# Start-up of the first layer: input loads, first normalisation, and the software pipeline that feeds the opening projections

A Trainium2 kernel in Tile, reviewed for correctness before it was run.

## The reference

~~~python
import math
import jax
import jax.numpy as jnp
from jax import lax
import numpy as np
D_MODEL = 1024
BATCH = 1
SEQ = 512
DEPTH = 2
HEAD_DIM = 64
N_MIXERS = 4
HEADS_PER_MIXER = D_MODEL // (N_MIXERS * HEAD_DIM)
MIX_WIDTH = N_MIXERS * HEADS_PER_MIXER * HEAD_DIM
A_HEADS = HEADS_PER_MIXER
DILATED_BRANCHES = ((128, 1), (512, 4), (2048, 16))
B_Q_HEADS = HEADS_PER_MIXER
B_KV_HEADS = HEADS_PER_MIXER // 2
B_GROUP = B_Q_HEADS // B_KV_HEADS
B_RADIUS = 128
C_HEADS = HEADS_PER_MIXER
C_QK_DIM = HEAD_DIM // 2
C_V_DIM = HEAD_DIM
D_HEADS = HEADS_PER_MIXER
D_Q_RANK = 3 * D_MODEL // 8
D_KV_RANK = D_MODEL // 8
D_NOPE_DIM = HEAD_DIM
D_ROPE_DIM = HEAD_DIM // 2
D_V_DIM = HEAD_DIM
ROPE_THETA = 10000.0
N_ALIBI_HEADS = A_HEADS + B_Q_HEADS + C_HEADS
QUERY_BLOCK = 128
D_FF = ((8 * D_MODEL + 767) // 768) * 256
A_IN = 3 * A_HEADS * HEAD_DIM
B_IN = (B_Q_HEADS + 2 * B_KV_HEADS) * HEAD_DIM
C_IN = C_HEADS * (4 * C_QK_DIM + C_V_DIM)
D_IN = D_Q_RANK + D_KV_RANK + D_ROPE_DIM
IN_WIDTH = A_IN + B_IN + C_IN + D_IN
IN_SPLITS = (A_IN, A_IN + B_IN, A_IN + B_IN + C_IN)
RMS_EPS = 1e-6
NEG_INF = -1e30
LAMBDA_STD = 0.1
kernel_name = 'hybrid_parallel_head_group_encoder'
def _rms_norm(x, g, eps=RMS_EPS):
    xf = x.astype(jnp.float32)
    y = xf * lax.rsqrt(jnp.mean(xf * xf, axis=-1, keepdims=True) + eps)
    return (y * g.astype(jnp.float32)).astype(x.dtype)
def _alibi_slopes():
    j = jnp.arange(1, N_ALIBI_HEADS + 1, dtype=jnp.float32)
    return jnp.exp2(-8.0 * j / N_ALIBI_HEADS)
def _rope_tables(pos):
    half = D_ROPE_DIM // 2
    inv = jnp.power(ROPE_THETA, -jnp.arange(half, dtype=jnp.float32) / half)
    ang = pos[..., None] * inv
    return jnp.cos(ang), jnp.sin(ang)
def _rope(x, cos, sin):
    half = x.shape[-1] // 2
    xf = x.astype(jnp.float32)
    x1, x2 = xf[..., :half], xf[..., half:]
    return jnp.concatenate([x1 * cos - x2 * sin, x1 * sin + x2 * cos], axis=-1).astype(x.dtype)
def _halo_blocks(a, axis, blk, nb):
    T = a.shape[axis]
    pad = [(0, 0)] * a.ndim
    pad[axis] = (blk, nb * blk - T + blk)
    ap = jnp.pad(a, pad)
    ap = ap.reshape(a.shape[:axis] + (nb + 2, blk) + a.shape[axis + 1:])
    prev = lax.slice_in_dim(ap, 0, nb, axis=axis)
    cur = lax.slice_in_dim(ap, 1, nb + 1, axis=axis)
    nxt = lax.slice_in_dim(ap, 2, nb + 2, axis=axis)
    return jnp.concatenate([prev, cur, nxt], axis=axis + 1)
def _banded_attention(q, k, v, pos, slope, radius, sink=None):
    bsz, G, R, T, Dk = q.shape
    W = radius
    nb = -(-T // W)
    qb = jnp.pad(q, ((0, 0), (0, 0), (0, 0), (0, nb * W - T), (0, 0))).reshape(bsz, G, R, nb, W, Dk)
    kb = _halo_blocks(k, 2, W, nb)
    vb = _halo_blocks(v, 2, W, nb)
    qp = jnp.pad(pos, ((0, 0), (0, nb * W - T))).reshape(bsz, nb, W)
    kp = _halo_blocks(pos, 1, W, nb)
    qi = jnp.arange(nb * W).reshape(nb, W)
    ki = (jnp.arange(nb)[:, None] - 1) * W + jnp.arange(3 * W)[None, :]
    valid = ((ki[:, None, :] >= 0) & (ki[:, None, :] < T)
             & (jnp.abs(qi[:, :, None] - ki[:, None, :]) <= radius))
    dist = jnp.abs(qp[:, :, :, None] - kp[:, :, None, :])
    s = jnp.einsum('bgrnqd,bgnkd->bgrnqk', qb, kb, preferred_element_type=jnp.float32)
    s = s - slope.astype(jnp.float32)[None, :, :, None, None, None] * dist[:, None, None]
    s = jnp.where(valid, s, NEG_INF)
    m = jnp.max(s, axis=-1)
    if sink is not None:
        sk = sink.astype(jnp.float32)[None, :, :, None, None]
        m = jnp.maximum(m, sk)
    p = jnp.exp(s - m[..., None])
    den = jnp.sum(p, axis=-1)
    if sink is not None:
        den = den + jnp.exp(sk - m)
    o = jnp.einsum('bgrnqk,bgnkd->bgrnqd', p.astype(v.dtype), vb,
                   preferred_element_type=jnp.float32) / den[..., None]
    lse = m + jnp.log(den)
    o = o.reshape(bsz, G, R, nb * W, -1)[:, :, :, :T]
    lse = lse.reshape(bsz, G, R, nb * W)[..., :T]
    return o, lse
def _dilated_mixture(q, k, v, pos, slopes):
    bsz, H, T, Dh = q.shape
    outs, lses = [], []
    for window, d in DILATED_BRANCHES:
        n = T // d
        def fold(a, d=d, n=n):
            return a.reshape(bsz, H, n, d, -1).transpose(0, 3, 1, 2, 4).reshape(bsz * d, H, n, a.shape[-1])
        pf = pos.reshape(bsz, n, d).transpose(0, 2, 1).reshape(bsz * d, n)
        o, lse = _banded_attention(fold(q)[:, :, None], fold(k), fold(v), pf,
                                   slopes[:, None], window // (2 * d))
        outs.append(o[:, :, 0].reshape(bsz, d, H, n, Dh).transpose(0, 2, 3, 1, 4).reshape(bsz, H, T, Dh))
        lses.append(lse[:, :, 0].reshape(bsz, d, H, n).transpose(0, 2, 3, 1).reshape(bsz, H, T))
    wts = jax.nn.softmax(jnp.stack(lses), axis=0)
    return jnp.einsum('ibht,ibhtd->bhtd', wts, jnp.stack(outs)).astype(q.dtype)
def _query_blocks(a):
    bsz, H, T, D = a.shape
    return a.reshape(bsz, H, T // QUERY_BLOCK, QUERY_BLOCK, D).transpose(2, 0, 1, 3, 4)
def _merge_query_blocks(o):
    nq, bsz, H, Q, D = o.shape
    return o.transpose(1, 2, 0, 3, 4).reshape(bsz, H, nq * Q, D)
def _diff_attention(q1, q2, k1, k2, v, pos, slopes, lam):
    bsz, H, T, _ = q1.shape
    pb = pos.reshape(bsz, T // QUERY_BLOCK, QUERY_BLOCK).transpose(1, 0, 2)
    def block(args):
        q1b, q2b, pq = args
        bias = -slopes[None, :, None, None] * jnp.abs(pq[:, None, :, None] - pos[:, None, None, :])
        a1 = jax.nn.softmax(jnp.einsum('bhqd,bhkd->bhqk', q1b, k1, preferred_element_type=jnp.float32) + bias, axis=-1)
        a2 = jax.nn.softmax(jnp.einsum('bhqd,bhkd->bhqk', q2b, k2, preferred_element_type=jnp.float32) + bias, axis=-1)
        return jnp.einsum('bhqk,bhkd->bhqd', (a1 - lam * a2).astype(v.dtype), v,
                          preferred_element_type=jnp.float32)
    return _merge_query_blocks(lax.map(block, (_query_blocks(q1), _query_blocks(q2), pb)))
def _mla_attention(q_nope, q_rope, k_nope, k_rope, v):
    def block(args):
        qn, qr = args
        s = (jnp.einsum('bhqd,bhkd->bhqk', qn, k_nope, preferred_element_type=jnp.float32)
             + jnp.einsum('bhqd,bkd->bhqk', qr, k_rope, preferred_element_type=jnp.float32))
        p = jax.nn.softmax(s, axis=-1)
        return jnp.einsum('bhqk,bhkd->bhqd', p.astype(v.dtype), v, preferred_element_type=jnp.float32)
    return _merge_query_blocks(lax.map(block, (_query_blocks(q_nope), _query_blocks(q_rope))))
def _hybrid_token_mixer(h, pos, cos, sin, layer, w_in, sink, lq1, lk1, lq2, lk2,
                        g_diff, g_q, g_kv, w_uq, w_ukv, w_out):
    bsz, T, _ = h.shape
    slopes = _alibi_slopes()
    sl_b = slopes[:B_Q_HEADS]
    sl_c = slopes[B_Q_HEADS:B_Q_HEADS + C_HEADS]
    sl_a = slopes[B_Q_HEADS + C_HEADS:]
    z = jnp.einsum('btd,de->bte', h, w_in)
    z_a, z_b, z_c, z_d = jnp.split(z, IN_SPLITS, axis=-1)
    qa, ka, va = [t.reshape(bsz, T, A_HEADS, HEAD_DIM).transpose(0, 2, 1, 3)
                  for t in jnp.split(z_a, 3, axis=-1)]
    o_a = _dilated_mixture(qa * HEAD_DIM ** -0.5, ka, va, pos, sl_a)
    o_a = o_a.transpose(0, 2, 1, 3).reshape(bsz, T, A_HEADS * HEAD_DIM)
    qb, kb, vb = jnp.split(z_b, (B_Q_HEADS * HEAD_DIM, (B_Q_HEADS + B_KV_HEADS) * HEAD_DIM), axis=-1)
    qb = qb.reshape(bsz, T, B_KV_HEADS, B_GROUP, HEAD_DIM).transpose(0, 2, 3, 1, 4) * HEAD_DIM ** -0.5
    kb = kb.reshape(bsz, T, B_KV_HEADS, HEAD_DIM).transpose(0, 2, 1, 3)
    vb = vb.reshape(bsz, T, B_KV_HEADS, HEAD_DIM).transpose(0, 2, 1, 3)
    o_b, _ = _banded_attention(qb, kb, vb, pos, sl_b.reshape(B_KV_HEADS, B_GROUP), B_RADIUS,
                               sink.reshape(B_KV_HEADS, B_GROUP))
    o_b = o_b.transpose(0, 3, 1, 2, 4).reshape(bsz, T, B_Q_HEADS * HEAD_DIM).astype(h.dtype)
    qc, kc, vc = jnp.split(z_c, (C_HEADS * 2 * C_QK_DIM, C_HEADS * 4 * C_QK_DIM), axis=-1)
    qc = qc.reshape(bsz, T, C_HEADS, 2, C_QK_DIM).transpose(3, 0, 2, 1, 4) * C_QK_DIM ** -0.5
    kc = kc.reshape(bsz, T, C_HEADS, 2, C_QK_DIM).transpose(3, 0, 2, 1, 4)
    vc = vc.reshape(bsz, T, C_HEADS, C_V_DIM).transpose(0, 2, 1, 3)
    lam_init = 0.8 - 0.6 * math.exp(-0.3 * layer)
    f32 = jnp.float32
    lam = (jnp.exp(jnp.sum(lq1.astype(f32) * lk1.astype(f32)))
           - jnp.exp(jnp.sum(lq2.astype(f32) * lk2.astype(f32))) + lam_init)
    o_c = _diff_attention(qc[0], qc[1], kc[0], kc[1], vc, pos, sl_c, lam)
    o_c = _rms_norm(o_c, g_diff) * (1.0 - lam_init)
    o_c = o_c.transpose(0, 2, 1, 3).reshape(bsz, T, C_HEADS * C_V_DIM).astype(h.dtype)
    cq, ckv, kr = jnp.split(z_d, (D_Q_RANK, D_Q_RANK + D_KV_RANK), axis=-1)
    qd = jnp.einsum('btr,re->bte', _rms_norm(cq, g_q), w_uq).reshape(bsz, T, D_HEADS, D_NOPE_DIM + D_ROPE_DIM)
    q_nope = qd[..., :D_NOPE_DIM]
    q_rope = _rope(qd[..., D_NOPE_DIM:], cos[:, :, None], sin[:, :, None])
    kv = jnp.einsum('btr,re->bte', _rms_norm(ckv, g_kv), w_ukv).reshape(bsz, T, D_HEADS, D_NOPE_DIM + D_V_DIM)
    k_nope, v_d = kv[..., :D_NOPE_DIM], kv[..., D_NOPE_DIM:]
    k_rope = _rope(kr, cos, sin)
    d_scale = (D_NOPE_DIM + D_ROPE_DIM) ** -0.5
    o_d = _mla_attention(q_nope.transpose(0, 2, 1, 3) * d_scale, q_rope.transpose(0, 2, 1, 3) * d_scale,
                         k_nope.transpose(0, 2, 1, 3), k_rope, v_d.transpose(0, 2, 1, 3))
    o_d = o_d.transpose(0, 2, 1, 3).reshape(bsz, T, D_HEADS * D_V_DIM).astype(h.dtype)
    mix = jnp.concatenate([o_a, o_b, o_c, o_d], axis=-1)
    return jnp.einsum('btm,md->btd', mix, w_out)
def _swiglu(h, w_gate_up, w_down):
    g, u = jnp.split(jnp.einsum('btd,df->btf', h, w_gate_up), 2, axis=-1)
    return jnp.einsum('btf,fd->btd', jax.nn.silu(g) * u, w_down)
def setup_inputs(seed: int = 0) -> dict:
    key = jax.random.key(seed)
    ks = jax.random.split(key, 23)
    L, D = DEPTH, D_MODEL
    f32 = jnp.float32
    def dense(k, shape, fan_in, gain=1.0):
        return gain * fan_in ** -0.5 * jax.random.normal(k, shape, f32)
    def norm_gain(k, n):
        return 1.0 + 0.05 * jax.random.normal(k, (L, n), f32)
    return {
        'x': jax.random.normal(ks[0], (BATCH, SEQ, D), f32),
        'c': jax.random.normal(ks[1], (BATCH, D), f32),
        'positions': (jax.random.randint(ks[2], (BATCH, 1), 0, SEQ, dtype=jnp.int32)
                      + jnp.arange(SEQ, dtype=jnp.int32)[None, :]),
        'w_ada': dense(ks[3], (L, D, 6 * D), D, 0.5),
        'b_ada': 0.01 * jax.random.normal(ks[4], (L, 6 * D), f32),
        'g_pre_mix': norm_gain(ks[5], D),
        'g_post_mix': norm_gain(ks[6], D),
        'w_in': dense(ks[7], (L, D, IN_WIDTH), D),
        'sink_logits': 0.5 * jax.random.normal(ks[8], (L, B_Q_HEADS), f32),
        'lam_q1': LAMBDA_STD * jax.random.normal(ks[9], (L, C_QK_DIM), f32),
        'lam_k1': LAMBDA_STD * jax.random.normal(ks[10], (L, C_QK_DIM), f32),
        'lam_q2': LAMBDA_STD * jax.random.normal(ks[11], (L, C_QK_DIM), f32),
        'lam_k2': LAMBDA_STD * jax.random.normal(ks[12], (L, C_QK_DIM), f32),
        'g_diff': norm_gain(ks[13], C_V_DIM),
        'g_mla_q': norm_gain(ks[14], D_Q_RANK),
        'g_mla_kv': norm_gain(ks[15], D_KV_RANK),
        'w_uq': dense(ks[16], (L, D_Q_RANK, D_HEADS * (D_NOPE_DIM + D_ROPE_DIM)), D_Q_RANK),
        'w_ukv': dense(ks[17], (L, D_KV_RANK, D_HEADS * (D_NOPE_DIM + D_V_DIM)), D_KV_RANK),
        'w_out': dense(ks[18], (L, MIX_WIDTH, D), MIX_WIDTH),
        'g_pre_ffn': norm_gain(ks[19], D),
        'g_post_ffn': norm_gain(ks[20], D),
        'w_gate_up': dense(ks[21], (L, D, 2 * D_FF), D),
        'w_down': dense(ks[22], (L, D_FF, D), D_FF),
    }
def reference(x, c, positions, w_ada, b_ada, g_pre_mix, g_post_mix, w_in, sink_logits,
              lam_q1, lam_k1, lam_q2, lam_k2, g_diff, g_mla_q, g_mla_kv, w_uq, w_ukv,
              w_out, g_pre_ffn, g_post_ffn, w_gate_up, w_down):
    pos = positions.astype(jnp.float32)
    cos, sin = _rope_tables(pos)
    c_act = jax.nn.silu(c)
    for layer in range(DEPTH):
        mod = jnp.einsum('bd,de->be', c_act, w_ada[layer]) + b_ada[layer]
        sh_m, sc_m, gt_m, sh_f, sc_f, gt_f = [m[:, None, :] for m in jnp.split(mod, 6, axis=-1)]
        h = _rms_norm(x, g_pre_mix[layer]) * (1.0 + sc_m) + sh_m
        mix = _hybrid_token_mixer(h, pos, cos, sin, layer, w_in[layer], sink_logits[layer],
                                  lam_q1[layer], lam_k1[layer], lam_q2[layer], lam_k2[layer],
                                  g_diff[layer], g_mla_q[layer], g_mla_kv[layer],
                                  w_uq[layer], w_ukv[layer], w_out[layer])
        x = x + gt_m * _rms_norm(mix, g_post_mix[layer])
        h = _rms_norm(x, g_pre_ffn[layer]) * (1.0 + sc_f) + sh_f
        x = x + gt_f * _rms_norm(_swiglu(h, w_gate_up[layer], w_down[layer]), g_post_ffn[layer])
    return x
_drawn_inputs = setup_inputs
def setup_inputs(seed=0):
    import zlib
    import numpy as np
    out = dict(_drawn_inputs(seed))
    spreads = {}
    factors = {'sink_logits': 28.072,
     'lam_q1': 8.0,
     'lam_k1': 8.0,
     'lam_q2': 2.669,
     'lam_k2': 3.662,
     'g_diff': 15.4,
     'g_mla_q': 8.0,
     'g_mla_kv': 8.0,
     'g_post_ffn': 2.863}
    for name, (base, spread) in spreads.items():
        noise = np.random.default_rng([zlib.crc32(name.encode()), seed]).standard_normal(out[name].shape)
        drawn = base * np.exp(spread * noise) if base else spread * noise
        out[name] = jnp.asarray(drawn.astype(out[name].dtype))
    for name, factor in factors.items():
        out[name] = (out[name] * factor).astype(out[name].dtype)
    return out
~~~

## The kernel before

This version passed the check below.

Parts that the change does not touch are left out, as marked.

~~~python
import math
from collections import deque
from contextlib import ExitStack
import numpy as np
import concourse.bass as bass
import concourse.tile as tile
from concourse import mybir
from concourse._compat import with_exitstack
from concourse.masks import make_identity
F32 = mybir.dt.float32
F32R = mybir.dt.float32r
BF16 = mybir.dt.bfloat16
I32 = mybir.dt.int32
A = mybir.AluOpType
AF = mybir.ActivationFunctionType
AX = mybir.AxisListType
L, D, T, FF = 2, 1024, 512, 2816
KC = D // 128
NT = T // 128
NF = FF // 128
EPS = 1e-6
NEG = -1e30
SLOPES = [2.0 ** (-8.0 * j / 12.0) for j in range(1, 13)]
SL_B, SL_C, SL_A = SLOPES[0:4], SLOPES[4:8], SLOPES[8:12]
D_SCALE = 96.0 ** -0.5
NB = 48
C_BADA, C_GPM, C_GQM, C_GPF, C_GQF = 0, 48, 56, 64, 72
C_GD, C_GQ, C_GKV, C_N = 80, 81, 84, 85
K_MA, K_MB, K_SM = 0, 4 * 896, 4 * 896 + 384
K_BLK, K_CQ, K_AQ, K_BQ, K_INV = 0, 2, 4, 6, 8
K_SMALL = 24
TILES_BIAS, TILES_PT = 3, 4
LENT = 4
EARLY = 6
SOFTMAX_FIRST = 40
ADA_TICKS = (4, 4, 4, 4, 2, 2, 4)
class Pool2:
    def __init__(self, tiles):
        self.full_free = deque(tiles)
        self.half_free = deque()
        self.home = {}
    def full(self):
        return self.full_free.popleft()
    def put(self, t):
        self.full_free.append(t)
    def half(self):
        if not self.half_free:
# ... lines 48 to 52 left out
        return self.half_free.popleft()
    def put_half(self, a):
        _, other, t = self.home[id(a)]
        for i, o in enumerate(self.half_free):
            if o is other:
                del self.half_free[i]
                del self.home[id(a)], self.home[id(other)]
                self.full_free.append(t)
                return
        self.half_free.append(a)
class Ring:
    def __init__(self, items):
        self.q = deque(items)
    def get(self):
        return self.q.popleft()
    def put(self, *xs):
        self.q.extend(xs)
def f(ap):
    return ap.bitcast(F32)
@with_exitstack
def hybrid_encoder(ctx: ExitStack, tc: tile.TileContext, x_in, c_in, pos_in, cols_in, rows_in, ktab_in, wada, wz, wst,
                   wva, wd2, wout, wgu, wdn, out):
    nc = tc.nc
    sb = ctx.enter_context(tc.tile_pool(name="sb", bufs=1))
    psp = ctx.enter_context(tc.tile_pool(name="psp", bufs=1, space=bass.MemoryType.PSUM))
    dr = ctx.enter_context(tc.tile_pool(name="dr", bufs=1, space=bass.MemoryType.DRAM))
    act, dve, pool, pe, sync = nc.scalar, nc.vector, nc.gpsimd, nc.tensor, nc.sync
    tags = {}
    def persist(name, shape, dt=F32):
        t = sb.tile(shape, dt, name=name)
        tags[id(t)] = name
        return t
    def retype(t, dt=F32):
        n = sb.tile([128, 1024], dt, name=tags[id(t)], tag=tags[id(t)])
        tags[id(n)] = tags[id(t)]
        return n
    bank = [psp.tile([128, 512], F32, name=f"bank{i}") for i in range(8)]
    hT = persist("hT", [128, 2, KC, T], F32R)
    W = Ring([persist(f"w{i}", [128, 1024], F32R) for i in range(8)])
    R = Pool2([persist(f"r{i}", [128, 1024], F32R) for i in range(NF)])
    RAW = Ring([persist(f"raw{i}", [128, 1024]) for i in range(4)])
    FS = Pool2([persist(f"f{i}", [128, 1024]) for i in range(8)])
    cact = persist("cact", [128, D])
    ident = persist("ident", [128, 128])
    kcst = persist("kcst", [128, K_SMALL])
    cols = persist("cols", [128, L, C_N])
    mod = persist("mod", [128, L, NB])
    rcol = persist("rcol", [128, 24])
    nsink = persist("nsink", [128, L * 4])
    nlam = persist("nlam", [128, L])
    pcol = persist("pcol", [128, NT])
    dcol = persist("dcol", [128, 16])
    ncol = persist("ncol", [128, 16])
    epst = persist("epst", [128, 1])
    one = persist("one", [128, 1])
    sml = persist("sml", [128, 128])
    state = {"s": 0}
    def small(n=1):
        s = state["s"]
        if s + n > 128:
            s = 0
        state["s"] = s + n
        return sml[:, s:s + n]
    x_mid = [dr.tile([T, D], F32, name=f"xmid{i}") for i in range(2 * L)]
    rows_d = [dr.tile([24, 128], F32, name=f"rowsd{i}") for i in range(2 * L)]
    tab_d = dr.tile([128, 6, T], F32, name="tabd")
    bias_d = dr.tile([128, 16, T], F32, name="biasd")
    rms_d = [dr.tile([24, 128], F32, name=f"rmsd{i}") for i in range(L)]
    den_d = [dr.tile([8, 128], F32, name=f"dend{i}") for i in range(6 * L)]
    tok_d = dr.tile([128, 256], F32, name="tokd")
    def dram_ap(t, offset, ap):
        a = t[:] if not isinstance(t, bass.AP) else t
        return bass.AP(tensor=a.tensor, offset=a.offset + offset, ap=ap)
    make_identity(nc, ident)
    dve.memset(epst[:], EPS)
    dve.memset(one[:], 1.0)
    sync.dma_start(cact[:], dram_ap(c_in, 0, [[0, 128], [1, D]]))
    todo = deque()
    def tick(n):
        for _ in range(n):
            if todo:
                todo.popleft()()
    def load_unit(src, w=1024, on_pool=False, tiles=None):
        raw = RAW.get()
        hi, lo = tiles or (W.get(), W.get())
        sync.dma_start(raw[:, :w], src)
        act.activation(hi[:, :w], raw[:, :w], AF.Copy)
        if on_pool:
            pool.tensor_tensor(lo[:, :w // 2], raw[:, :w // 2], f(hi[:, :w // 2]), A.subtract)
            dve.tensor_tensor(lo[:, w // 2:w], raw[:, w // 2:w], f(hi[:, w // 2:w]), A.subtract)
        else:
            dve.tensor_tensor(lo[:, :w], raw[:, :w], f(hi[:, :w]), A.subtract)
        RAW.put(raw)
        return hi, lo
    def free_unit(u):
        W.put(*u)
    def mm3(ps, a, b, start, stop):
        pe.matmul(ps, a[0], b[0], start=start, stop=False)
        pe.matmul(ps, a[0], b[1], start=False, stop=False)
        pe.matmul(ps, a[1], b[0], start=False, stop=stop)
    def hk(kc, lo, hi):
        return hT[:, 0, kc, lo:hi], hT[:, 1, kc, lo:hi]
    def gemm_z(ps, unit, lo=0, hi=T):
        for kc in range(KC):
            s = slice(kc * 128, kc * 128 + 128)
            mm3(ps[:, lo:hi], (unit[0][:, s], unit[1][:, s]), hk(kc, lo, hi), kc == 0, kc == KC - 1)
    def split(hi, lo, src):
        act.activation(hi, src, AF.Copy)
        dve.tensor_tensor(lo, src, f(hi), A.subtract)
    def ada_chunk(l, e):
        raw = RAW.get()
        sync.dma_start(raw[:], wada[l, e])
        dve.scalar_tensor_tensor(raw[:], raw[:], 1.0, cact[:], A.mult, A.mult, accum_out=mod[:, l, e:e + 1])
        RAW.put(raw)
    def col(l, c, n=8):
        return cols[:, l, c:c + n]
    def modcol(l, part):
        return mod[:, l, part * 8:part * 8 + 8]
    def add_bias(l, part):
        dve.tensor_tensor(modcol(l, part), modcol(l, part), col(l, C_BADA + part * 8), A.add)
    def make_rows(idx, ps, gate, pre):
        l, part, g = gate
        add_bias(l, part)
        dve.tensor_tensor(rcol[:, 0:8], modcol(l, part), col(l, g), A.mult)
        if pre:
            l, psc, psh, g = pre
            add_bias(l, psc)
            add_bias(l, psh)
            dve.scalar_tensor_tensor(rcol[:, 8:16], modcol(l, psc), 1.0, col(l, g), A.add, A.mult)
            dve.tensor_copy(rcol[:, 16:24], modcol(l, psh))
        n = 24 if pre else 8
        cols_to_rows(rcol[:, 0:n], n, rows_d[idx], ps)
    def rsqrt_col(ss, n):
        r = small()
        act.activation(r, ss, AF.Sqrt, bias=epst[:], scale=1.0 / n)
        dve.reciprocal(r, r)
        return r
    def rsqrt_cols(v, n):
        y, t = small(n), small(n)
        dve.tensor_scalar(y.bitcast(I32), v.bitcast(I32), -0.5, float(0x5F3759DF), A.mult, A.add)
        dve.tensor_scalar(v, v, -0.5, None, A.mult)
        for _ in range(4):
            dve.tensor_tensor(t, y, y, A.mult)
# ... lines 196 to 198 left out
    def cols_to_rows(c, n, d, ps):
        tmp = RAW.get()
        pe.transpose(ps[0:n, 0:128], c, ident[:])
        act.activation(tmp[0:n, 0:128], ps[0:n, 0:128], AF.Copy)
        sync.dma_start(d[0:n, :], tmp[0:n, 0:128])
        RAW.put(tmp)
    def boundary_start(idx, src, pre):
        st = {"idx": idx, "src": src, "pre": pre}
        names = ("G", "S", "H") if pre else ("G",)
        for i, nme in enumerate(names):
            st[nme] = FS.full()
            sync.dma_start(st[nme][:], dram_ap(rows_d[idx], i * D, [[0, 128], [1, D]]))
        st["scr"] = FS.half()
        st["junk"] = st["scr"][:, 0:256].bitcast(BF16)
        st["own"] = [FS.full() for _ in range(min(4, len(FS.full_free)))]
        st["raw"] = [RAW.get(), RAW.get()]
        st["ring"] = Ring(st["own"] + st["raw"] + ([cact] if idx else []))
        return st
    def boundary_end(st):
        for nme in ("G", "S", "H") if st["pre"] else ("G",):
            FS.put(st[nme])
        for t in st["own"]:
            FS.put(t)
        RAW.put(*st["raw"])
        FS.put_half(st["scr"])
    def boundary_tile(st, t, y, dst):
        xt, yt = st["ring"].get(), st["ring"].get()
        rows = slice(t * 128, t * 128 + 128)
        sync.dma_start(xt[:], st["src"][rows, :])
        ss = small(4)
        for e in range(2):
            h = slice(e * 512, e * 512 + 512)
            act.activation(st["junk"], y[e][:], AF.Square, accum_out=ss[:, e:e + 1])
            h = slice((1 - e) * 512, (1 - e) * 512 + 512)
            dve.tensor_tensor(yt[:, h], y[1 - e][:], st["G"][:, h], A.mult)
        s1 = small()
        dve.tensor_tensor(s1, ss[:, 0:1], ss[:, 1:2], A.add)
        r1 = rsqrt_col(s1, D)
        for e in range(2):
            h = slice(e * 512, e * 512 + 512)
            dve.scalar_tensor_tensor(xt[:, h], yt[:, h], r1, xt[:, h], A.mult, A.add)
            if not st["pre"] and t == NT - 1:
                sync.dma_start(dst[rows, h], xt[:, h])
            if st["pre"]:
                act.activation(st["junk"], xt[:, h], AF.Square, accum_out=ss[:, 2 + e:3 + e])
        if st["pre"] or t < NT - 1:
            sync.dma_start(dst[rows, :], xt[:])
        if st["pre"]:
            s2 = small()
            dve.tensor_tensor(s2, ss[:, 2:3], ss[:, 3:4], A.add)
            r2 = rsqrt_col(s2, D)
            for e in range(2):
                h = slice(e * 512, e * 512 + 512)
                dve.scalar_tensor_tensor(yt[:, h], xt[:, h], r2, st["S"][:, h], A.mult, A.mult)
                (pool, dve)[e].tensor_tensor(yt[:, h], yt[:, h], st["H"][:, h], A.add)
# ... lines 254 to 262 left out
    BS, BT, BO, BG = Ring(bank[0:2]), Ring(bank[2:4]), Ring(bank[6:8]), Ring(bank[4:6])
    env = {}
    def evac(ps, scale, lo=None):
        raw = RAW.get()
        hi = raw[:, 0:512].bitcast(F32R)
# ... lines 268 to 302 left out
    def fill_tile():
        fst["k"] += 1
        while fst["steps"] and fst["done"] < fst["n"] * fst["k"] / fst["tiles"]:
            fst["done"] += 1
            fst["steps"].popleft()()
    def z_steps(unit, use, cuts=4, done=None):
        st = {}
        def part(a, b):
# ... lines 311 to 348 left out
    def softmax(kind, l, h, i, S, w, ks):
        with tc.high_priority(offset=SOFTMAX_FIRST):
            P = env["P"].get()
# ... lines 352 to 372 left out
    def softmax_diff(l, h, i, qs, ks_):
        with tc.high_priority(offset=SOFTMAX_FIRST):
            PP = env["PP"].get()
            nm, r = small(2), small()
            den = (dcol[:, h * 4 + i:h * 4 + i + 1], small())
            for m in range(2):
                S = BS.get()
# ... lines 380 to 388 left out
    def attn_head(kind, l, h, score, vap):
        O = BO.get()
        for half in range(2):
# ... lines 392 to 394 left out
            for i in (2 * half, 2 * half + 1):
                a, b = key_range(kind, i)
                w, ks = (b - a) * 128, slice(a * 128, b * 128)
                if kind == "C":
                    PP = softmax_diff(l, h, i, *score)
                    P = PP[:, 0:512]
                else:
                    S = BS.get()
                    score(S, w, h, i, ks)
                    P = softmax(kind, l, h, i, S, w, ks)
# ... lines 405 to 428 left out
        return O
    def pair_out(O0, O1, m=None):
        m = FS.half() if m is None else m
        act.activation(m[0:64], O0[64:128], AF.Copy)
# ... lines 433 to 437 left out
    def store_mix(chunk, m, free=True):
        r = R.full()
        split(r[:, 0:512], r[:, 512:1024], m)
        if free:
            FS.put_half(m)
        env["mix"][chunk] = r
    def norm_steps(d, p, chunk, m):
        st = {}
        def rows():
# ... lines 447 to 452 left out
            for j in range(2):
                sync.dma_start(raw[j * 64:j * 64 + 64, 0:512], dram_ap(d, j * 512, [[0, 64], [1, 512]]))
            st["raw"] = raw
        def divide():
# ... lines 457 to 467 left out
    def tables():
        pr = retype(R.full())
        pi, pf = pr[:, 0:512], pr[:, 512:1024]
        sync.dma_start(pi.bitcast(I32), dram_ap(pos_in, 0, [[0, 128], [1, T]]))
        dve.tensor_copy(pf, pi.bitcast(I32))
        pc = small(2 * NT)
        sync.dma_start(pc[:, 0:NT].bitcast(I32), pos_in.rearrange("(t p) -> p t", p=128))
        dve.tensor_copy(pcol[:], pc[:, 0:NT].bitcast(I32))
        dve.tensor_scalar(pc[:, NT:2 * NT], pcol[:], -1.0, None, A.mult)
        nd = [FS.half() for _ in range(NT)]
        for i in range(NT):
# ... lines 479 to 483 left out
    def bias_a(i, pair):
        b = RAW.get()
        o = K_MA + 2 * pair * 896 + 384 - 128 * i
        sync.dma_start(b[:].rearrange("p (h s) -> p h s", h=2), ktab_in[:, o:o + 1792].rearrange("p (h s) -> p h s", h=2)[:, :, 0:512])
        for j in range(2):
            pool.tensor_tensor(b[:, j * 512:j * 512 + 512], b[:, j * 512:j * 512 + 512], env["nd"][i], A.add)
        sync.dma_start(bias_d[:, i * 4 + 2 * pair:i * 4 + 2 * pair + 2, :], b[:].rearrange("p (h s) -> p h s", h=2))
        RAW.put(b)
    def angles():
        tmp = retype(R.full())
        w = NT * 16
        N, AN, Q = (tmp[:, i * w:i * w + w] for i in range(3))
        P4 = AN.rearrange("p (t c) -> p t c", c=16)
        inv = kcst[:, K_INV:K_INV + 16]
        for t in range(NT):
            dve.tensor_scalar(P4[:, t, :], inv, pcol[:, t:t + 1], None, A.mult)
        dve.tensor_scalar(N, AN, 1.0 / (2.0 * math.pi), 12582912.0, A.mult, A.add)
        dve.tensor_scalar(N, N, 12582912.0, None, A.subtract)
        for c in (-6.28125, -1.93500518798828125e-3, -3.0199159819567e-7):
            dve.scalar_tensor_tensor(AN, N, c, AN, A.mult, A.add)
        dve.tensor_scalar(N, AN, math.pi / 2, None, A.add)
        dve.tensor_scalar(Q, N, math.pi, -2.0 * math.pi, A.is_gt, A.mult)
        dve.tensor_tensor(Q, Q, N, A.add)
        PI = 3.1415925
# ... lines 508 to 511 left out
        W4 = retype(W.get())
        full = W4[:].rearrange("p (s t g c) -> p s t g c", s=2, g=8, c=16)
        for g in range(8):
            pool.tensor_scalar(full[:, 0, :, g, :], Q.rearrange("p (t c) -> p t c", c=16), 1.0, 1.0, A.mult, A.mult)
            pool.tensor_scalar(full[:, 1, :, g, :], P4, 1.0 if g % 2 else -1.0, 1.0, A.mult, A.mult)
        R.put(retype(tmp, F32R))
        return W4
    def angles_out(W4):
        tok = W4[:].rearrange("p (s t c) -> p s t c", s=2, c=128)
        for j in range(2):
# ... lines 522 to 525 left out
            b = RAW.get()
            act.activation(b[:, 0:512], ps[:], AF.Copy)
            BG.put(ps)
            sync.dma_start(tab_d[:, 4 + j, :], b[:, 0:512])
            RAW.put(b)
        W.put(retype(W4, F32R))
    def mixer(l, tile2=None):
        env["mix"] = {}
        env["reserve"] = 1
        queue = deque([("z", u) for u in (10, 7, 8, 9, 0, 2)] + [("v", u) for u in range(2)]
                      + [("z", u) for u in (1, 3, 6, 4, 5)] + [("e", 0), ("e", 1)] + [("o", u) for u in (2, 0, 1, 3)])
        ready = env["ready"] = {}
        got = {}
        def load_next():
            k = queue.popleft()
            src = {"z": wz, "e": wd2, "v": wva}[k[0]][l, k[1]] if k[0] != "o" else wout[l, 0, k[1]]
            ready[k] = load_unit(src, 1024, True)
        def prefetch():
            while queue and len(W.q) >= 2 + env["reserve"]:
                load_next()
        def take(*k):
            while k not in ready:
                load_next()
            return ready.pop(k)
        def done(u):
            free_unit(u)
            prefetch()
        VC = [R.half() for _ in range(NT)]
        VBt = [R.half() for _ in range(2)]
        VB = [VBt[t // 2][:, (t % 2) * 256:(t % 2) * 256 + 256] for t in range(NT)]
        def st_cols(j):
            return slice(j * 128, j * 128 + 128)
        def z_part(ps, u, j, kc, a=0, b=T):
            mm3(ps[:, a:b], (u[0][:, st_cols(j)], u[1][:, st_cols(j)]), hk(kc, a, b), kc == 0, kc == KC - 1)
        def v_part(ps, u, t, kc):
            s = slice(512, 960)
            mm3(ps[:, 0:448], hk(kc, t * 128, t * 128 + 128), (u[0][:, s], u[1][:, s]), kc == 0, kc == KC - 1)
        if l == 0:
            zb, vb = bank[0:4], bank[4:8]
            us = [load_unit(wst[l, kc], 960) for kc in range(3)]
            for kc in range(KC):
                start0(kc)
                for j in range(4):
                    z_part(zb[j], us[kc], j, kc)
                for t in range(NT):
                    v_part(vb[t], us[kc], t, kc)
                free_unit(us[kc])
                if kc + 3 < KC:
                    us.append(load_unit(wst[l, kc + 3], 960))
            order = range(8)
            for _ in range(LENT):
                R.put(retype(RAW.get(), F32R))
        else:
            zb, vb = [bank[i] for i in (0, 4, 1, 5)], [bank[i] for i in (2, 6, 3, 7)]
            us = env.pop("us") + [load_unit(wst[l, kc], 960, True) for kc in range(EARLY, KC)]
            for half in range(2):
                for j in range(4):
                    for kc in range(KC):
                        z_part(zb[j], us[kc], j, kc, half * 256, half * 256 + 256)
                    if half == 0 and j == 0:
                        tile2(0)[0][2]()
                if half == 0:
                    tile2(0)[0][3]()
                    boundary_end(tile2(0)[0])
                for t in (2 * half, 2 * half + 1):
                    for kc in range(KC):
                        v_part(vb[t], us[kc], t, kc)
            for kc in range(KC):
                if kc >= EARLY:
                    free_unit(us[kc])
                else:
                    R.put(us[kc][0])
                    R.put(us[kc][1])
            order = [0, 4, 1, 5, 2, 6, 3, 7]
        prefetch()
        bk = [bank[i] for i in order]
        BG.q, BS.q, BT.q, BO.q = deque(bk[0:2]), deque(bk[2:4]), deque(bk[4:6]), deque(bk[6:8])
        def c_q(p):
            def use(ps):
                xy = split32(ps[:], kcst[:, K_CQ + p:K_CQ + p + 1])
                got["cq", p] = stacks4(xy, True)
                W.put(xy)
            return use
        def c_k(p):
            def use(ps):
                xy = split32(ps[:], 1.0)
                got["ck", p] = stacks4(xy, False)
                W.put(xy)
# ... lines 614 to 621 left out
        for t in range(NT):
            v_hilo(VC[t], vb[t][:, 0:256])
            v_hilo(VB[t], vb[t][:, 320:448])
            act.activation(kr[:, t * 64:t * 64 + 64], vb[t][:, 256:320], AF.Copy)
        cfp = [retype(R.full()) for _ in range(2)]
        cf = [t[:, j * 512:j * 512 + 512] for t in cfp for j in range(2)]
        def cf_use(j):
            return lambda ps: act.activation(cf[j], ps[:], AF.Copy)
        if l == 0:
            env["nd"] = tables()
            ang = angles()
        def c_attn(p, qk):
            Os = [attn_head("C", l, 2 * p + j, qk, half_of(VC)) for j in range(2)]
            for s in qk[0] + qk[1]:
                R.put_half(s)
            return Os
        lam_init = 0.8 - 0.6 * math.exp(-0.3 * l)
        def cf_squares(p):
            def run():
                if p == 0:
                    got["cfv"] = small(16)
                v = FS.half()
                ps = BG.get()
                act.activation(v, ms[p], AF.Square)
                for i in range(NT):
                    pe.matmul(ps[:, i * 2:i * 2 + 2], v[:, i * 128:i * 128 + 128], kcst[:, K_BLK:K_BLK + 2], start=True, stop=True)
                c = slice(p * 8, p * 8 + 8)
                d = dcol[:, c]
                dve.scalar_tensor_tensor(d, d, EPS, d, A.mult, A.mult)
                dve.scalar_tensor_tensor(got["cfv"][:, c].rearrange("p (j i) -> p i j", j=2), ps[:, 0:8].rearrange("p (i j) -> p i j", j=2),
                                         1.0 / 64, d.rearrange("p (j i) -> p i j", j=2), A.mult, A.add)
                BG.put(ps)
                FS.put_half(v)
            return run
        def cf_root():
# ... lines 657 to 661 left out
            for h in range(4):
                o = (h % 2) * 64
                sync.dma_start(w[o:o + 64, (h // 2) * 512:(h // 2) * 512 + 512], dram_ap(rms_d[l], (8 + 4 * h) * 128, [[0, 64], [1, 512]]))
            got["gd"] = small()
            dve.tensor_scalar(got["gd"], col(l, C_GD, 1), 1.0 - lam_init, None, A.mult)
        def cf_norm(p):
            def run():
# ... lines 669 to 679 left out
        def dc_squares(i):
            def run():
                if i == 0:
                    got["dcv"] = small(8)
                us, n, g = groups[i]
                ps = BG.get()
                sq = [FS.half() for _ in us[:2]]
                for j, u in enumerate(us):
                    act.activation(sq[j > 0], cf[u], AF.Square)
                    if j:
                        pool.tensor_tensor(sq[0], sq[0], sq[1], A.add)
# ... lines 691 to 694 left out
                for t in sq:
                    FS.put_half(t)
            return run
        def dc_root():
# ... lines 699 to 702 left out
            w = got["dc"] = retype(W.get())
            sync.dma_start(w[:], dram_ap(rms_d[l], 0, [[0, 128], [1, 1024]]))
        def dc_norm(i):
            def run():
# ... lines 707 to 833 left out
        def d_pair(p):
            O = [attn_head("D", l, 2 * p + j, d_score, half_of(VD)) for j in range(2)]
# ... lines 836 to 863 left out
        VA = []
# ... lines 865 to 878 left out
        def a_attn(p, q, k, kl):
            def a_score(S, w, h, i, ks):
                scores64(S, w, q, k, kl, h % 2, i, ks)
            O = [attn_head("A", l, 2 * p + j, a_score, half_of(VA)) for j in range(2)]
# ... lines 883 to 893 left out
        def c_pair(p):
            O = c_attn(p, (got["cq", p], got["ck", p]))
# ... lines 896 to 916 left out
        def b_pair(p):
# ... lines 918 to 923 left out
            O = [attn_head("B", l, 2 * p + j, b_score, lambda kt, h: VB[kt][:, (h // 2) * 128:(h // 2) * 128 + 128])
# ... lines 925 to 947 left out
        for v in VBt:
            R.put_half(v)
        env["reserve"] = 0
        prefetch()
        for t in env["nd"]:
            FS.put_half(t)
        pf.append(FS.full())
        env["P"] = Ring([t[:, j * 512:j * 512 + 512] for j in range(2) for t in pf])
        fill_with(mixed(n, ticks * ADA_TICKS[6]), 8)
# ... lines 957 to 959 left out
        fill_rest()
        R.put_half(got["ksr"])
        for v in VD:
            R.put_half(v)
        for step in n:
            step()
# ... lines 966 to 969 left out
    def y_mm(ps, a, u, t, first, last):
        s = slice(t * 128, t * 128 + 128)
        for j in range(2):
            mm3(ps[:], (a[j][:, s], a[j][:, 512 + t * 128:640 + t * 128]),
# ... lines 974 to 977 left out
    def out_gemm(l, yb, st, rows, tile_done, preload):
# ... lines 979 to 982 left out
        ready = env["ready"]
        e0 = [ready.pop(("o", kp)) if ("o", kp) in ready else load_unit(wout[l, 0, kp], on_pool=True) for kp in kps]
        for t0 in (0, 2):
            for n in range(3):
                for t in (t0, t0 + 1):
                    y_mm(yb[t][0], pair(kps[n]), e0[n], t, n == 0, False)
        e1 = [load_unit(wout[l, 1, kp], tiles=(R.full(), R.full())) for kp in kps]
        tick(len(todo))
        rows()
# ... lines 992 to 1007 left out
        for _ in range(2):
            FS.put(retype(R.full()))
    def down_gemm(l, a, tile2):
        nk, tail = NF // 2, 4
        held = []
        for e in range(2):
            for n in range(nk):
                u = load_unit(wdn[l, e, n])
                if e and n >= nk - tail:
                    held.append((n, u))
                    continue
                for t in range(NT):
                    y_mm(bank[4 * e + t], (a[2 * n], a[2 * n + 1]), u, t, n == 0, n == nk - 1)
                free_unit(u)
        if l + 1 < L:
            for j in range(2 * (nk - tail)):
                R.put(a.pop(j))
            env["us"] = [load_unit(wst[l + 1, kc], 960, True, (R.full(), R.full())) for kc in range(EARLY)]
        for t in range(NT):
            for n, u in held:
                y_mm(bank[4 + t], (a[2 * n], a[2 * n + 1]), u, t, False, n == nk - 1)
            boundary_tile(*tile2(t))
            if t >= 2 and l + 1 < L:
                tile2(0)[0][t - 2]()
        for _, u in held:
            free_unit(u)
    def ffn(l, yb, st, us, rows, tile2):
        banks = Ring([b for y in yb for b in y])
        a = {}
        def finish(j, pg, pu):
            sg = FS.half()
            act.activation(sg, pg[:], AF.Silu)
            dve.tensor_tensor(sg, sg, pu[:], A.mult)
            a[j] = R.full()
            split(a[j][:, 0:512], a[j][:, 512:1024], sg)
            FS.put_half(sg)
            banks.put(pg, pu)
        early = len(us)
        us = [(*us[j], banks.get(), banks.get()) for j in range(early)]
        for half in range(2):
            for n, (ug, uu, pg, pu) in enumerate(us):
                gemm_z(pg, ug, half * 256, half * 256 + 256)
                if half == 0 and n == 0:
                    st[2]()
                gemm_z(pu, uu, half * 256, half * 256 + 256)
            if half == 0:
                st[3]()
                boundary_end(st)
        for j, (ug, uu, pg, pu) in enumerate(us):
            finish(j, pg, pu)
            free_unit(ug)
            free_unit(uu)
        for j in range(early, NF):
            pg, pu = banks.get(), banks.get()
            ug = load_unit(wgu[l, j, 0])
            gemm_z(pg, ug)
            free_unit(ug)
            uu = load_unit(wgu[l, j, 1])
            gemm_z(pu, uu)
            free_unit(uu)
            finish(j, pg, pu)
            tick(3 if j > early else 0)
        tick(len(todo))
        ps = banks.get()
        rows(ps)
        banks.put(ps)
        down_gemm(l, a, tile2)
        for t in a.values():
            R.put(t)
    sync.dma_start(kcst[:], ktab_in[:, K_SM:K_SM + K_SMALL])
    sync.dma_start(cols[:], cols_in)
    for _ in range(LENT):
        RAW.put(retype(R.full()))
    rw = FS.half()
    sync.dma_start(rw[:, 0:L * 132], dram_ap(rows_in, 0, [[0, 128], [1, L * 132]]))
    dve.tensor_scalar(nsink[:], rw[:, 0:L * 4], -1.0, None, A.mult)
    for l in range(L):
        b = L * 4 + l * 128
        lam_init = 0.8 - 0.6 * math.exp(-0.3 * l)
        e = small(2)
        for j in range(2):
            o = b + j * 64
            dve.tensor_tensor_reduce(rw[:, o:o + 32], rw[:, o:o + 32], rw[:, o + 32:o + 64], 1.0, 0.0, A.mult, A.add,
                                     e[:, j:j + 1])
        act.activation(e, e, AF.Exp)
        dve.tensor_tensor(e[:, 0:1], e[:, 1:2], e[:, 0:1], A.subtract)
        dve.tensor_scalar(nlam[:, l:l + 1], e[:, 0:1], -lam_init, None, A.add)
    FS.put_half(rw)
    act.activation(cact[:], cact[:], AF.Silu)
    xs = [FS.full() for _ in range(NT)]
    for t in range(NT):
        sync.dma_start(xs[t][:], x_in[t * 128:t * 128 + 128, :])
    junk = RAW.get()
    for t in range(NT):
        ss = small(2)
        for e in range(2):
            act.activation(junk[:, e * 512:e * 512 + 512], xs[t][:, e * 512:e * 512 + 512], AF.Square, accum_out=ss[:, e:e + 1])
        s1 = small()
        dve.tensor_tensor(s1, ss[:, 0:1], ss[:, 1:2], A.add)
        r = rsqrt_col(s1, D)
        dve.tensor_scalar(xs[t][:], xs[t][:], r, None, A.mult)
        for k in range(KC):
            pe.transpose(bank[k][:, t * 128:t * 128 + 128], xs[t][:, k * 128:k * 128 + 128], ident[:])
    RAW.put(junk)
    xT = [FS.half() for _ in range(KC)]
    for k in range(KC):
        act.activation(xT[k], bank[k][:], AF.Copy)
    for t in range(NT):
        FS.put(xs[t])
    def start0(k):
        ada_chunk(0, 8 + k)
        ada_chunk(0, k)
        sc, sh = mod[:, 0, 8 + k:9 + k], mod[:, 0, k:k + 1]
        dve.tensor_tensor(sc, sc, col(0, C_BADA + 8 + k, 1), A.add)
        dve.tensor_tensor(sh, sh, col(0, C_BADA + k, 1), A.add)
        s = small()
        dve.scalar_tensor_tensor(s, sc, 1.0, col(0, C_GPM + k, 1), A.add, A.mult)
        act.activation(hT[:, 0, k, :], xT[k], AF.Identity, bias=sh, scale=s)
        act.activation(xT[k], xT[k], AF.Identity, bias=sh, scale=s)
        dve.tensor_tensor(hT[:, 1, k, :], xT[k], f(hT[:, 0, k, :]), A.subtract)
        FS.put_half(xT[k])
    for e in range(16, 40):
        todo.append(lambda e=e: ada_chunk(0, e))
    src = x_in
    for l in range(L):
        mixer(l, tile2 if l else None)
        yb = out_banks()
        dst = x_mid[2 * l]
        st = {}
        def rows1():
            make_rows(2 * l, yb[3][1], (l, 2, C_GQM), (l, 4, 3, C_GPF))
            st.update(boundary_start(2 * l, src, True))
        def tile1(t):
            boundary_tile(st, t, yb[t], dst)
        us = []
        out_gemm(l, yb, st, rows1, tile1, lambda: us.extend((load_unit(wgu[l, j, 0]), load_unit(wgu[l, j, 1])) for j in range(2)))
        for e in range(40, 48):
            if l == 0:
                todo.append(lambda e=e: ada_chunk(0, e))
        if l + 1 < L:
            for e in range(48):
                todo.append(lambda e=e: ada_chunk(l + 1, e))
        last = l + 1 == L
        src2, src = dst, out if last else x_mid[2 * l + 1]
        st2 = {}
        def tile2(t, l=l, src2=src2, src=src, st2=st2, last=last):
            if not st2:
                st2.update(boundary_start(2 * l + 1, src2, not last))
            return st2, t, (bank[t], bank[4 + t]), src
        ffn(l, yb, st, us, lambda ps: make_rows(2 * l + 1, ps, (l, 5, C_GQF), None if last else (l + 1, 1, 0, C_GPM)), tile2)
def _columns(v):
    return np.ascontiguousarray(v.reshape(-1, 128).T)
def _table():
    t = np.zeros((128, K_SM + K_SMALL), np.float32)
    p = np.arange(128)[:, None]
    d = p - (np.arange(896)[None, :] - 384)
    n = (np.abs(d) <= 64).astype(int) + ((d % 4 == 0) & (np.abs(d) <= 256)) + (d % 16 == 0)
    for h in range(4):
        t[:, K_MA + h * 896:K_MA + h * 896 + 896] = np.where(n > 0, np.log(np.maximum(n, 1)) / SL_A[h], NEG)
    d = p - (np.arange(384)[None, :] - 128)
    t[:, K_MB:K_MB + 384] = np.where(np.abs(d) <= 128, 0.0, NEG)
    s = t[:, K_SM:]
    s[:, K_BLK:K_BLK + 2] = (p // 64) == np.arange(2)[None, :]
    s[:, K_INV:K_INV + 16] = np.power(np.float32(10000.0), -np.arange(16, dtype=np.float32) / np.float32(16))
    for pair in range(2):
# ... lines 1173 to 1179 left out
def _prepare(x, c, positions, w_ada, b_ada, g_pre_mix, g_post_mix, w_in, sink_logits, lam_q1, lam_k1, lam_q2, lam_k2,
# ... lines 1181 to 1183 left out
    ins["cols"] = np.stack([np.concatenate(
        [_columns(v[l]) for v in (b_ada, g_pre_mix, g_post_mix, g_pre_ffn, g_post_ffn)]
        + [np.tile(g_diff[l], 2)[:, None], _columns(g_mla_q[l]), _columns(g_mla_kv[l])], axis=1) for l in range(L)], axis=1)
# ... lines 1187 to 1192 left out
    st = np.concatenate([1280 + r(128), 1536 + r(128), 1408 + r(128), 1664 + r(128), 1792 + r(256), kr,
                         np.roll(kr, 16), 1152 + r(128)])
    ins["wst"] = w_in[:, :, st].reshape(L, KC, 128, 960)
    ins["wva"] = np.stack([np.stack([_chunk(w_in[l][u * 512:u * 512 + 512], 512 + r(256)) for u in range(2)]) for l in range(L)])
    qn = np.concatenate([h * 96 + r(64) for h in range(4)])
# ... lines 1198 to 1205 left out
    ins["wout"] = halves(w_out)
    ins["wgu"] = w_gate_up.reshape(L, KC, 128, 2, NF, 128).transpose(0, 4, 3, 2, 1, 5).reshape(L, NF, 2, 128, 1024)
    ins["wdn"] = halves(w_down)
    return {k: np.ascontiguousarray(v) for k, v in ins.items()}
def kernel(**inputs):
# ... lines 1211 to 1214 left out
    for name, a in _prepare(**{k: np.asarray(v) for k, v in inputs.items()}).items():
        arrays[f"in_{name}_dram"] = a
        args.append(nc.dram_tensor(f"in_{name}_dram", a.shape, mybir.dt.from_np(a.dtype), kind="ExternalInput").ap())
    args.append(nc.dram_tensor("out_0_dram", (T, D), F32, kind="ExternalOutput").ap())
# ... lines 1219 to 1223 left out
~~~

## The change

The change shortens the kernel's opening. The `x` loads are issued first on the sync queue, with `cact` and `cols` moved to the scalar queue. The constants that the first GEMM does not need are postponed into `small_inputs()`.
The first sum of squares and the PSUM evacuation are divided between ScalarE and VectorE, and `1 + b_ada` is computed once as `badd`. The layer-0 loop now prepares `hT` chunks and weights two steps ahead of the matmuls.

~~~diff
--- before.py
+++ after.py
@@ -122,12 +122,16 @@
     tok_d = dr.tile([128, 256], F32, name="tokd")
     def dram_ap(t, offset, ap):
         a = t[:] if not isinstance(t, bass.AP) else t
         return bass.AP(tensor=a.tensor, offset=a.offset + offset, ap=ap)
+    xs = [FS.full() for _ in range(NT)]
+    for t in range(NT):
+        sync.dma_start(xs[t][:], x_in[t * 128:t * 128 + 128, :])
+    act.dma_start(cact[:], dram_ap(c_in, 0, [[0, 128], [1, D]]))
+    act.dma_start(cols[:], cols_in)
     make_identity(nc, ident)
     dve.memset(epst[:], EPS)
     dve.memset(one[:], 1.0)
-    sync.dma_start(cact[:], dram_ap(c_in, 0, [[0, 128], [1, D]]))
     todo = deque()
     def tick(n):
         for _ in range(n):
             if todo:
@@ -561,18 +565,22 @@
             s = slice(512, 960)
             mm3(ps[:, 0:448], hk(kc, t * 128, t * 128 + 128), (u[0][:, s], u[1][:, s]), kc == 0, kc == KC - 1)
         if l == 0:
             zb, vb = bank[0:4], bank[4:8]
-            us = [load_unit(wst[l, kc], 960) for kc in range(3)]
+            us, ahead = [], 2
+            for kc in range(ahead):
+                start0(kc)
+                us.append(load_unit(wst[l, kc], 960))
             for kc in range(KC):
-                start0(kc)
+                if kc + ahead < KC:
+                    start0(kc + ahead)
+                    us.append(load_unit(wst[l, kc + ahead], 960))
                 for j in range(4):
                     z_part(zb[j], us[kc], j, kc)
                 for t in range(NT):
                     v_part(vb[t], us[kc], t, kc)
                 free_unit(us[kc])
-                if kc + 3 < KC:
-                    us.append(load_unit(wst[l, kc + 3], 960))
+            small_inputs()
             order = range(8)
             for _ in range(LENT):
                 R.put(retype(RAW.get(), F32R))
         else:
@@ -1073,56 +1081,61 @@
         banks.put(ps)
         down_gemm(l, a, tile2)
         for t in a.values():
             R.put(t)
-    sync.dma_start(kcst[:], ktab_in[:, K_SM:K_SM + K_SMALL])
-    sync.dma_start(cols[:], cols_in)
+    def small_inputs():
+        sync.dma_start(kcst[:], ktab_in[:, K_SM:K_SM + K_SMALL])
+        rw = FS.half()
+        sync.dma_start(rw[:, 0:L * 132], dram_ap(rows_in, 0, [[0, 128], [1, L * 132]]))
+        dve.tensor_scalar(nsink[:], rw[:, 0:L * 4], -1.0, None, A.mult)
+        for l in range(L):
+            b = L * 4 + l * 128
+            lam_init = 0.8 - 0.6 * math.exp(-0.3 * l)
+            e = small(2)
+            for j in range(2):
+                o = b + j * 64
+                dve.tensor_tensor_reduce(rw[:, o:o + 32], rw[:, o:o + 32], rw[:, o + 32:o + 64], 1.0, 0.0, A.mult, A.add,
+                                         e[:, j:j + 1])
+            act.activation(e, e, AF.Exp)
+            dve.tensor_tensor(e[:, 0:1], e[:, 1:2], e[:, 0:1], A.subtract)
+            dve.tensor_scalar(nlam[:, l:l + 1], e[:, 0:1], -lam_init, None, A.add)
+        FS.put_half(rw)
     for _ in range(LENT):
         RAW.put(retype(R.full()))
-    rw = FS.half()
-    sync.dma_start(rw[:, 0:L * 132], dram_ap(rows_in, 0, [[0, 128], [1, L * 132]]))
-    dve.tensor_scalar(nsink[:], rw[:, 0:L * 4], -1.0, None, A.mult)
-    for l in range(L):
-        b = L * 4 + l * 128
-        lam_init = 0.8 - 0.6 * math.exp(-0.3 * l)
-        e = small(2)
-        for j in range(2):
-            o = b + j * 64
-            dve.tensor_tensor_reduce(rw[:, o:o + 32], rw[:, o:o + 32], rw[:, o + 32:o + 64], 1.0, 0.0, A.mult, A.add,
-                                     e[:, j:j + 1])
-        act.activation(e, e, AF.Exp)
-        dve.tensor_tensor(e[:, 0:1], e[:, 1:2], e[:, 0:1], A.subtract)
-        dve.tensor_scalar(nlam[:, l:l + 1], e[:, 0:1], -lam_init, None, A.add)
-    FS.put_half(rw)
     act.activation(cact[:], cact[:], AF.Silu)
-    xs = [FS.full() for _ in range(NT)]
-    for t in range(NT):
-        sync.dma_start(xs[t][:], x_in[t * 128:t * 128 + 128, :])
     junk = RAW.get()
     for t in range(NT):
         ss = small(2)
-        for e in range(2):
-            act.activation(junk[:, e * 512:e * 512 + 512], xs[t][:, e * 512:e * 512 + 512], AF.Square, accum_out=ss[:, e:e + 1])
+        lo, hi = slice(0, 512), slice(512, 1024)
+        act.activation(junk[:, lo], xs[t][:, lo], AF.Square, accum_out=ss[:, 0:1])
+        dve.scalar_tensor_tensor(junk[:, hi], xs[t][:, hi], 1.0, xs[t][:, hi], A.mult, A.mult, accum_out=ss[:, 1:2])
         s1 = small()
         dve.tensor_tensor(s1, ss[:, 0:1], ss[:, 1:2], A.add)
         r = rsqrt_col(s1, D)
         dve.tensor_scalar(xs[t][:], xs[t][:], r, None, A.mult)
         for k in range(KC):
             pe.transpose(bank[k][:, t * 128:t * 128 + 128], xs[t][:, k * 128:k * 128 + 128], ident[:])
     RAW.put(junk)
     xT = [FS.half() for _ in range(KC)]
-    for k in range(KC):
-        act.activation(xT[k], bank[k][:], AF.Copy)
-    for t in range(NT):
-        FS.put(xs[t])
+    badd = small(8)
+    dve.tensor_scalar(badd, col(0, C_BADA + 8), 1.0, None, A.add)
+    def first_tiles():
+        for k in range(KC):
+            if k % 2:
+                dve.tensor_copy(xT[k], bank[k][:])
+            else:
+                act.activation(xT[k], bank[k][:], AF.Copy)
+        for t in range(NT):
+            FS.put(xs[t])
     def start0(k):
         ada_chunk(0, 8 + k)
         ada_chunk(0, k)
         sc, sh = mod[:, 0, 8 + k:9 + k], mod[:, 0, k:k + 1]
-        dve.tensor_tensor(sc, sc, col(0, C_BADA + 8 + k, 1), A.add)
+        s = small()
+        dve.scalar_tensor_tensor(s, sc, badd[:, k:k + 1], col(0, C_GPM + k, 1), A.add, A.mult)
         dve.tensor_tensor(sh, sh, col(0, C_BADA + k, 1), A.add)
-        s = small()
-        dve.scalar_tensor_tensor(s, sc, 1.0, col(0, C_GPM + k, 1), A.add, A.mult)
+        if k == 0:
+            first_tiles()
         act.activation(hT[:, 0, k, :], xT[k], AF.Identity, bias=sh, scale=s)
         act.activation(xT[k], xT[k], AF.Identity, bias=sh, scale=s)
         dve.tensor_tensor(hT[:, 1, k, :], xT[k], f(hT[:, 0, k, :]), A.subtract)
         FS.put_half(xT[k])
~~~

## The check

The check is the build for the chip, then a run in the instruction-level simulator with its race detector on. The run must end, and the outputs must be finite and agree with the reference within bounds. The ways it can end:

A. it passes
B. a data race: two accesses to the same memory (SBUF, PSUM or DRAM) that nothing orders, a PSUM bank conflict among them
C. a semaphore race: a wait that different increments can meet, or an increment or clear that is not ordered with a wait and can change what the wait sees
D. deadlock or hang: instructions wait on each other for ever, whether the build finds the cycle, the simulator stops, or the run times out
E. NaN or inf turns up in an output or on the way
F. wrong values: finite, but they differ from the reference by more than the check allows
G. a read of memory that was never written or still holds another tile's data, or an access out of bounds
H. the build refuses the kernel: no space, an operand or instruction that the hardware rules do not allow, or a check of the builder such as low-precision accumulation
I. the chip stops the program with an error

## The review, before the run

**FS pool.** There are eight full tiles. `xs` takes f0 to f3 at the top, and the eight `xT` halves use all of f4 to f7, so the pool is empty until `first_tiles()` runs `FS.put(xs[t])`. Nothing asks for an FS tile in between: `ada_chunk` and `load_unit` use RAW and W only. `rw = FS.half()` comes after the loop, when all eight tiles are back. It lands on f0, whose earlier readers (the transposes of `xs[0]`) are tracked by Tile. Safe.

**W and RAW rings.** Two units are loaded up front, a third is taken at kc=0, and `free_unit(us[kc])` follows. The peak is 6 of 8 W tiles, as before. The loop loads kc+2 for kc=0..5, so `us` reaches eight entries and each `us[kc]` exists when used. RAW makes 16 `ada_chunk` and 8 `load_unit` get/put pairs in both versions. The four tiles retyped after the loop are therefore the same ones, and no new slot order arises.

**hT pipeline.** `start0(0)` and `start0(1)` run before the loop, and trip kc runs `start0(kc + 2)` up to 7. Every chunk is written once in program order before its `z_part` and `v_part`. Writes to chunk kc+2 and reads of chunk kc touch disjoint slices.

**PSUM.** The transposes fill all eight banks. `first_tiles()` is emitted inside `start0(0)`, before the first `z_part`, whose `start=True` overwrites bank 0. So each evacuation precedes the matmuls on its bank in program order, and Tile orders them. Even banks go to ScalarE and odd ones to VectorE, so the two engines never read the same bank here. The Trainium skill's page "PSUM — Partial Sum Buffer" allows VectorE to read PSUM and lets both engines read in parallel on different banks. Each VectorE copy has a single PSUM input.

**Late constants.** `kcst`, `nsink` and `nlam` are now written after the layer-0 GEMM loop. Their readers (`c_q`, `angles`, `cf_squares` and the softmaxes among them) are all emitted later, and no `tick` runs in the loop. `cols` and `epst` are written before `badd` and `rsqrt_col`. `small_inputs`, `first_tiles` and `start0` are all defined before `mixer(0)` is called.

**Modulation.** `s = (sc + (1 + b)) * g` equals the old expression up to rounding. The scale columns `mod[:, 0, 8:16]` no longer receive their bias in place. No one reads them later: the only pre-mix use in `make_rows` is `(l + 1, 1, 0, C_GPM)`, which is layer 1 and calls its own `add_bias`. `sh` still gets its bias before its use.

**Sum of squares.** ScalarE writes `junk[:, lo]` and `ss[:, 0:1]`; VectorE writes `junk[:, hi]` and `ss[:, 1:2]`. These are disjoint bytes, and the add that reads both is tracked. The `accum_out` form is the one `ada_chunk` already uses, without a prior clear.

**DMA on the scalar queue.** These are plain fp32 copies without a cast, which the Trainium skill's page "DMA: Bandwidth & Descriptors" allows from ACT. Tile supplies the semaphores, including the wait of the in-place Silu on `cact`.

**Least trusted: the `sml` ring of 128 columns.** Reuse there is not checked for meaning; a value overwritten too early would simply be wrong. The normalisation takes 4 × 4 = 16 columns, so `badd` holds 16..23, the eight `s` take 24..31, and `small_inputs` takes 32..35. `badd` is safe through `start0(7)`.
Later allocations start at 36 instead of 28. That shift of 8 can move where a multi-column request wraps, wasting at most 15 columns. The long-lived `got["cfv"]` spans its own 16 columns, at most 16 for the softmaxes of the first B pair, and 32 in `rsqrt_cols`. That is at most 64, or 79 with the worst waste, so it fits. Some of this code is elided, so a small doubt stays.

**Numerics.** Only summation order and one rounding change.

Chances: A 91%, B 1%, C 1%, D 1%, E 1%, F 3%, G 1%, H 1%, I 0%.

Forecast: A.

## The result

The version passed the check. It also gave the right result on a Trainium2 chip.

## An earlier try

An earlier version of this change read memory that it had not written, or went out of bounds:

~~~text
RuntimeError: Attempt to read data for sbuf tensor sml_127 (id: 54) accessed memory that's uninitialized
~~~

From that version to this one:

~~~diff
--- before.py
+++ after.py
@@ -1111,20 +1111,20 @@
         s1 = small()
         dve.tensor_tensor(s1, ss[:, 0:1], ss[:, 1:2], A.add)
         r = rsqrt_col(s1, D)
         dve.tensor_scalar(xs[t][:], xs[t][:], r, None, A.mult)
         for k in range(KC):
             pe.transpose(bank[k][:, t * 128:t * 128 + 128], xs[t][:, k * 128:k * 128 + 128], ident[:])
     RAW.put(junk)
     xT = [FS.half() for _ in range(KC)]
     badd = small(8)
+    dve.tensor_scalar(badd, col(0, C_BADA + 8), 1.0, None, A.add)
     def first_tiles():
-        dve.tensor_scalar(badd, col(0, C_BADA + 8), 1.0, None, A.add)
         for k in range(KC):
             if k % 2:
                 dve.tensor_copy(xT[k], bank[k][:])
             else:
                 act.activation(xT[k], bank[k][:], AF.Copy)
         for t in range(NT):
             FS.put(xs[t])
     def start0(k):
         ada_chunk(0, 8 + k)
~~~

## Which parts matter

Each of these was run through the same check:

- the change without its part at lines 1103 to 1104 (from `for e in range(2):`) of the kernel before: passed the check

## Why

**The order of `badd`, which the earlier try decides.** `start0(k)` computes `s` with `dve.scalar_tensor_tensor(s, sc, badd[:, k:k + 1], ...)`, and only after that does it reach `if k == 0: first_tiles()`. In the earlier try the `tensor_scalar` that fills `badd` stood inside `first_tiles()`.

In program order, `start0(0)` therefore read `badd` before anything had written it. Tile derives its dependencies from the order of the traced instructions, so the read could not be made to wait for the later write. The run stopped with `Attempt to read data for sbuf tensor sml_127 (id: 54) accessed memory that's uninitialized`.

The present version emits `dve.tensor_scalar(badd, col(0, C_BADA + 8), 1.0, None, A.add)` directly after `badd = small(8)`. That is before `mixer(0)` is called and so before any `start0`. Its own source, `cols`, is loaded by `act.dma_start(cols[:], cols_in)` near the top. The one-line move is the whole difference between the two versions.

**Evacuation of the eight banks.** The call to `first_tiles()` follows the transposes and comes before the first `ACTIVATE` that reads `xT[0]`. Both `start0(0)` and `start0(1)` stand before the loop, so all eight banks are read before the first `z_part` or `v_part` overwrites one. Calling it after the `hT` activation would repeat the earlier fault on `xT[0]` (not run).

**Constants that were postponed.** The loop and `start0` use `cols`, `mod`, `badd`, `cact` and `xT`, but not `kcst`, `nsink` or `nlam`. `small_inputs()` comes right after the loop. The printed readers, such as `c_q` with `K_CQ` and `angles` with `K_INV`, come later.

**Pools.** With `ahead = 2`, two units hold four W tiles. At kc=0 the third brings the peak to six of eight, and `free_unit(us[kc])` returns two. A lead of four would take all eight up front and ask an empty deque for a ninth at kc=0 (not run).

FS is fully taken from `xT` until `FS.put(xs[t])`, and neither `ada_chunk` nor `load_unit` draws from it. By the time `small_inputs()` asks for `rw`, all the `xT` halves are back.

**Modulation.** The scale's bias is now folded in as `(sc + (1 + b)) * g`, and the layer-0 pre-mix scale columns of `mod` stay without it. The only later use of a pre-mix scale in the printed code is in `make_rows` with `(l + 1, 1, 0, C_GPM)`, which concerns layer 1 and calls its own `add_bias`.

**Sum of squares.** The two halves write disjoint columns of `junk` and `ss`. The change without this part also passed, so the ScalarE and VectorE split is neither needed for correctness nor harmful to it.

**What is not settled.** The rotation of `sml` is now eight columns further on, through `badd`. That no live small value is overwritten cannot be counted completely, because some callers of `small()` are left out. The passing comparison shows only that no such overwrite pushed the outputs past the bounds. Nothing shown measures whether the start-up became faster.

## On a chip

The chip run also gave the right result, so an open question is how far that extends to other timings. The Trainium skill's page "PSUM — Partial Sum Buffer" says that two engines on one bank and quadrant at the same moment raise an error and can spoil data. Here the ScalarE and VectorE evacuations alternate between banks in `first_tiles()`, and Tile orders them against TensorE.

## The review in hindsight

The forecast was right. What decided it was placing each postponed piece in program order: "each evacuation precedes the matmuls on its bank in program order", and the readers of `kcst`, `nsink` and `nlam` "are all emitted later".

There is one real gap. The review says that "`cols` and `epst` are written before `badd` and `rsqrt_col`", which orders the source of `badd`. It also places `badd` in columns 16 to 23. It never states that the write of `badd` comes before its first read in `start0(0)`, although `first_tiles()` stands below that read in the same function. This is exactly where the earlier try failed.

The review did name `sml` as the place of least trust, but for wrap-around rather than for a missing first write. The printed lines would have closed the point in one sentence: `badd` is filled before `first_tiles` is even defined.

## What to carry to other kernels

When work is moved into a helper that is called part-way through another function, list every value the helper writes and check that its first reader is emitted after the call. Tile makes a read wait for the writes that come earlier in program order; a write that comes later is ordered after the read and gives it no protection, as the earlier try showed. For a deeper software pipeline, recount each pool at its peak trip, and check that every postponed constant is still written before its first reader.
